# Two-layer trunk of feed-forward, RWKV and attention blocks

A Trainium2 kernel in Tile, and a series of changes to it. Each change is traced through the code, then its result is given.

The kernel keeps the residual `h` as eight `[P, T]` tiles in SBUF and runs `ffn1`, `mix` and `ffn2` for each of two layers. Weights arrive by DMA and are split by ScalarE and VectorE into a high and a low float32r part, which `mm3` and `prod` multiply in three PE matmuls per step; the feed-forward part shares products between blocks through `P1`, `P2`, `T3` and `T4`. In `mix`, Python generators for projections, two `rwkv` head pairs and attention are interleaved, and each `rwkv` works on chunks of 64 steps with head `e` and chunk `c` placed in partition halves so that small matmuls run side by side. PSUM tiles use four tags with two one-bank slots each. The framework derives the waits from tile accesses; `behind` and `issue_after` add further order edges.

## The inputs

The reference program's inputs, by name, type and shape:

~~~text
x: float32 [1, 512, 1024]
c: float32 [1, 1024]
w_ada: float32 [2, 1024, 9216]
b_ada: float32 [2, 9216]
g_ffn1: float32 [2, 1024]
w_ffn1_in: float32 [2, 1024, 5632]
w_ffn1_out: float32 [2, 2816, 1024]
g_mix: float32 [2, 1024]
w_mix_in: float32 [2, 1024, 2560]
w_mix_out: float32 [2, 1024, 1024]
att_q_gain: float32 [2, 64]
att_k_gain: float32 [2, 64]
att_sinks: float32 [2, 8]
rwkv_mu: float32 [2, 1024]
rwkv_w0: float32 [2, 256]
rwkv_w_w2: float32 [2, 64, 256]
rwkv_a0: float32 [2, 256]
rwkv_a_w2: float32 [2, 64, 256]
rwkv_g_w2: float32 [2, 128, 256]
rwkv_k_k: float32 [2, 256]
rwkv_k_a: float32 [2, 256]
rwkv_r_k: float32 [2, 4, 64]
rwkv_gn_w: float32 [2, 256]
rwkv_gn_b: float32 [2, 256]
conv_w: float32 [2, 3, 256]
g_ffn2: float32 [2, 1024]
w_ffn2_in: float32 [2, 1024, 5632]
w_ffn2_out: float32 [2, 2816, 1024]
~~~

## The kernel

This version passes the check below. Parts that the changes do not touch are left out, as marked.

~~~python
import math
from contextlib import ExitStack, contextmanager, nullcontext
import concourse.bass as bass
import concourse.tile as tile
from concourse import mybir
from concourse._compat import with_exitstack
F32 = mybir.dt.float32
F32R = mybir.dt.float32r
I32 = mybir.dt.int32
AF = mybir.ActivationFunctionType
ALU = mybir.AluOpType
AXL = mybir.AxisListType
ORDER = mybir.DependencyInfo(mybir.DependencyClass.Sync, mybir.DependencyReason.DATA)
P = 128
D = 1024
T = 512
L = 2
KD = D // P
FF = 2816
NF = FF // P
EPS = 1e-6
GN_EPS = 64e-5
NB = T // P
CH = 64
NC = T // CH
HB = math.exp(-0.5) / 2
BASE = 16
PAD = 26
GAP = 448
GROUPS = ((0, 12), (12, 22))
RWKV_WORK, ATT_WORK, FILL_WORK = 30.5, 15.2, 129.6
def _columns(spec):
    cols, n = {}, 0
    for name, w in spec:
        cols[name] = (n, n + w)
        n += w
    return cols, n
PAR, NPAR = _columns((
# ... lines 39 to 42 left out
CON, NCON = _columns((
    ("ident", P), ("bones", P), ("su", CH), ("iu", CH), ("diag", CH),
    ("lev0", CH), ("lev1", CH), ("i64", CH), ("mc", P), ("mp", P), ("mq", P),
))
@with_exitstack
def trunk_kernel(ctx, tc, ins, out, layers=L, phases=("ffn1", "mix", "ffn2")):
    nc = tc.nc
    PSUM = bass.MemoryType.PSUM
    const = ctx.enter_context(tc.tile_pool(name="const", bufs=1))
    small_ = ctx.enter_context(tc.tile_pool(name="small", bufs=2))
    hp_ = ctx.enter_context(tc.tile_pool(name="hres", bufs=1))
    wp = ctx.enter_context(tc.tile_pool(name="wp", bufs=3))
    hn0 = ctx.enter_context(tc.tile_pool(name="hn0", bufs=2))
    hnp = ctx.enter_context(tc.tile_pool(name="hnp", bufs=2 * KD - 2))
    hnp.tile([P, GAP // 4], F32, name="gap", tag="gap", bufs=1)
    sp = ctx.enter_context(tc.tile_pool(name="sp", bufs=2))
    ps = ctx.enter_context(tc.tile_pool(name="ps", bufs=4, space=PSUM))
    dram = ctx.enter_context(tc.tile_pool(name="dram", bufs=1, space=bass.MemoryType.DRAM))
    tt, stt, ts = nc.vector.tensor_tensor, nc.vector.scalar_tensor_tensor, nc.vector.tensor_scalar
    act, mm = nc.scalar.activation, nc.tensor.matmul
    def E(name="e", dt=F32):
        return sp.tile([P, T], dt, name=name, tag="e", bufs=4)
    BANKS = ("mm", "r0", "r1", "x")
    turn = [0]
    def psum(shape, name, tag="x"):
        return ps.tile(shape, F32, name=name, tag=tag, bufs=2)
    def psmm(tags=("mm",)):
        turn[0] += 1
        return psum([P, T], "ps_mm", tags[turn[0] % len(tags)])
    def mm3(acc, w, k, x, sl, start, stop):
        wH, wL, xH, xL = w[0][:, k], w[1][:, k], x[0][:, sl], x[1][:, sl]
        mm(acc, wH, xH, start=start, stop=False)
        mm(acc, wH, xL, start=False, stop=False)
        mm(acc, wL, xH, start=False, stop=stop)
    def mm6(acc, w, k, x, start, stop):
        for n, (a, b) in enumerate(((0, 0), (0, 1), (1, 0))):
            for sl in HALVES:
                mm(acc[:, sl], w[a][:, k], x[b][:, sl], start=start and n == 0 and sl is HALVES[0], stop=stop and n == 2, skip_group_check=True)
    def split(hi, lo, src):
        nc.scalar.copy(hi, src)
        nc.vector.tensor_sub(lo, src, hi.bitcast(F32))
    def rows_of(k, names):
        pool = hnp if k else hn0
        return tuple(pool.tile([P, T], F32R, name=n, tag="hn") for n in names)
    ALL = slice(0, T)
    HALVES = (slice(0, T // 2), slice(T // 2, T))
    rows = (slice(0, CH), slice(CH, P))
    cT = const.tile([P, KD], F32, name="cT")
    nc.sync.dma_start(cT, ins["cT"])
    con = const.tile([P, NCON], F32, name="con")
    nc.sync.dma_start(con[:, :P], ins["con"][:, :P])
    h = []
    for i in range(KD):
        t = hp_.tile([P, T], F32, name=f"h{i}")
        nc.sync.dma_start(t, ins["xT"][i])
        h.append(t)
    par = const.tile([P, L, NPAR], F32, name="par")
    nc.sync.dma_start(par, ins["par"])
    const.tile([P, PAD], F32, name="pad")
    cact = const.tile([P, KD], F32, name="cact")
    act(cact, cT, AF.Silu)
    ones_f = sp.tile([P, P], F32, name="ones_f", tag="e", bufs=4)
    nc.vector.memset(ones_f, 1.0)
    ones_r = const.tile([P, P], F32R, name="ones_r")
    nc.scalar.copy(ones_r, ones_f)
    ones = ones_r.bitcast(F32)
    zero = const.tile([P, CH], F32, name="zero")
    nc.vector.memset(zero, 0.0)
    vals = {}
    for name, v in (("eps", EPS), ("eps64", 64 * EPS), ("gneps", GN_EPS), ("nhb", -HB)):
        t = const.tile([P, 1], F32, name=f"v_{name}")
        nc.vector.memset(t, v)
        vals[name] = t
    def prm(l, name):
        a, b = PAR[name]
        return par[:, l, a:b]
    def cst(name):
        a, b = CON[name]
        return con[:, a:b]
    def rep(name, n):
        a = cst(name)
        return a.unsqueeze(1).to_broadcast([P, n, a.shape[1]])
    def rep2(name, n):
        a = cst(name)
        return a.unsqueeze(1).unsqueeze(1).to_broadcast([P, 2, n, a.shape[1]])
    mod = {}
    ada_turn = [0]
    todo = [(l, i, k) for l in range(layers) for i in range(9) for k in range(KD)][2 * KD :]
    def ada_dot(out_, w, crep):
        stt(w, w, 1.0, crep, ALU.mult, ALU.mult, accum_out=out_)
    def ada_crep(pool):
        c = pool.tile([P, D], F32, name="crep", tag="crep", bufs=1)
        nc.sync.dma_start(c, ins["crep"])
        act(c, c, AF.Silu)
        return c
    def ada_steps(pool, crep, n, behind=None):
        cols = []
        for l, i, k in todo[:n]:
            ada_turn[0] += 1
            w = pool.tile([P, D], F32, name="wada", tag=("first", "third", "sum1")[ada_turn[0] % 3], bufs=1)
            nc.gpsimd.dma_start(w, ins["wadaT"][l, i, k])
            cols.append(w)
        with tc.issue_after(behind.ins) if behind else nullcontext():
            for m, (w, (l, i, k)) in enumerate(zip(cols, todo)):
                if (l, i) not in mod:
                    mod[l, i] = const.tile([P, KD], F32, name=f"mod{l}_{i}")
# ... lines 149 to 154 left out
    def ada_until(pool, crep, l, i):
        while todo and todo[0] <= (l, i, KD - 1):
            ada_steps(pool, crep, 1)
    def new_ss():
        return sp.tile([P, T], F32, name="ss", tag="ss")
    def add_ss(ss, i, sl=ALL):
        if ss is None:
            return
        if i == 0:
            act(ss[:, sl], h[0][:, sl], AF.Square)
        else:
            sq = square(i, sl)
            tt(ss[:, sl], ss[:, sl], sq, ALU.add)
    def square(i, sl):
        sq = E("sq")[:, sl]
        act(sq, h[i][:, sl], AF.Square)
        return sq
    def norm(l, g, ish, isc, ss):
        hn = [rows_of(k, ("hnH", "hnL")) for k in range(KD)]
        gm = small_.tile([P, KD], F32, name="gmod", tag="gmod")
        rstd = {}
        def scale(ks=slice(0, KD)):
            stt(gm[:, ks], mod[l, isc][:, ks], 1.0, prm(l, g)[:, ks], ALU.add, ALU.mult)
        def stats(sl, sqs):
            pt = psum([P, 2], "ps_ss")
            for b in range(2):
                cols = slice(b * P, (b + 1) * P)
                parts = [ss[:, sl][:, cols]] + [sq[:, cols] for sq in sqs]
                for n, x in enumerate(parts):
                    mm(pt[:, b : b + 1], x, ones[:, :1], start=n == 0, stop=n == len(parts) - 1)
            r = E("rstd")[:, :2]
            act(r, pt, AF.Sqrt, bias=vals["eps"], scale=1.0 / D)
            nc.vector.reciprocal(r, r)
            rstd[sl.start] = r
        def spread(sl):
            r, pt = rstd[sl.start], psum([P, T // 2], "ps_rstd", "r0" if sl.start else "x")
            for b in range(2):
                mm(pt[:, b * P : (b + 1) * P], r[:, b : b + 1].to_broadcast([P, P]), cst("ident"), start=True, stop=True)
            rstd[sl.start] = pt
        queue = []
        def apply(sl, ks):
            for i in ks:
                a, sh = hn[i][0][:, sl], mod[l, ish][:, i : i + 1]
                t = E("hn_t")[:, : T // 2]
                stt(t, h[i][:, sl], gm[:, i : i + 1], rstd[sl.start], ALU.mult, ALU.mult)
                queue.append((i, sl, t, sh, act(a, t, AF.Identity, bias=sh)))
                if len(queue) > 1:
                    low()
        def low():
            i, sl, t, sh, a = queue.pop(0)
            return a, stt(hn[i][1][:, sl], t, sh, hn[i][0][:, sl].bitcast(F32), ALU.add, ALU.subtract)
        return hn, scale, stats, spread, apply, low
    loads = []
    def load_w(src, n=KD, raw=None, pair=None):
        w = raw or wp.tile([P, KD, P], F32, name="wraw", tag="wraw", bufs=2)
        wH, wL = pair or (wp.tile([P, KD, P], F32R, name=x, tag=x, bufs=4) for x in ("wH", "wL"))
        loads.append(nc.sync.dma_start(w[:, :n], src))
        split(wH[:, :n], wL[:, :n], w[:, :n])
        return wH, wL
    @contextmanager
    def behind_all(marks):
        with ExitStack() as stack:
            for m in marks:
                stack.enter_context(tc.issue_after(m.ins))
            yield
    def projector(srcs, hn, tags, pts=None, ahead=0, ready=None):
        ws, marks = ready or ([], ())
        def fetch(n):
            with behind_all(marks):
                ws.extend(load_w(s) for s in srcs[len(ws) : n])
# ... lines 225 to 244 left out
    def residual(pt, i, gate, ss, sl=ALL):
        done = stt(h[i][:, sl], pt, gate[:, i : i + 1], h[i][:, sl], ALU.mult, ALU.add)
        add_ss(ss, i, sl)
        return done
    def last_residual(pt, i, gate, ss, sl):
        residual(pt, i, gate, None, sl)
        return None if ss is None else square(i, sl)
    HAND = {mybir.EngineType.DVE, mybir.EngineType.Activation}
# ... lines 253 to 255 left out
        def run(pt, seq, sl, first, at=()):
            for n, (w, k, x) in enumerate(seq):
                mm3(pt, w, k, x, sl, first and n == 0, n == len(seq) - 1)
                for m, f in at:
                    if m == n:
                        f()
        def half(i, pt, sl):
            return last_residual(pt, i, gate, ss, sl)
        def bank():
            return psmm(BANKS[1:3])[:, : T // 2]
# ... lines 266 to 290 left out
    def ffn(l, w_in, w_pair, w_out, hn, im, ss, need, then, ready, first=None):
        H2 = T // 2
        lo_, hi_ = HALVES
        with tc.tile_pool(name="act", bufs=1) as ap_:
            com = {n: tuple(ap_.tile([P, 4, H2], F32R, name=x, tag="com", bufs=8) for x in ("comH", "comL")) for n in ("P1", "P2", "T3", "T4")}
            ap_.tile([P, (512 - GAP) // 4], F32, name="gap", tag="gap")
# ... lines 297 to 299 left out
            def flush():
                for f in waiting:
                    done[0] = f()
                waiting.clear()
            def hl(w):
                pair = tuple(wp.tile([P, KD, P], F32R, name=x, tag=x, bufs=4) for x in ("wH", "wL"))
                split(*pair, w)
                return pair
            def raw(src, tag=None):
                w = (ap_.tile if tag else wp.tile)([P, KD, P], F32, name=tag or "wraw", tag=tag or "wraw", bufs=1 if tag else 2)
                with tc.issue_after(after[0].ins) if after[0] else nullcontext():
                    nc.sync.dma_start(w, src)
                return w
            def plus(w, src):
                nc.gpsimd.dma_start(w, src, accum_op=ALU.add)
            def new_x(p):
                X = tuple(ap_.tile([P, 2, T], F32R, name=x, tag="act", bufs=12) for x in ("actH", "actL"))
                for i in range(2):
                    xs[2 * p + i] = tuple(x[:, i] for x in X)
                return X
            rows_, sums = [], {}
            def whole(n):
                for k in (2 * n, 2 * n + 4):
                    x = ap_.tile([P, 2, T], F32, name="x", tag="act", bufs=12)
                    for i in range(2):
                        tt(x[:, i], *(t.bitcast(F32) for t in hn[k + i]), ALU.add)
                    rows_.append(x)
            def combine(name):
# ... lines 328 to 330 left out
                q = sums["P2"] if name == "T4" else ap_.tile([P, 4, H2], F32, name="q", tag=tags[name], bufs=1)
                sums[name] = q
                for n in range(2):
                    x1, x2, y = rows_[2 * n], rows_[2 * n + 1], q[:, 2 * n : 2 * n + 2]
                    if name == "P1":
                        tt(y, x1[:, :, lo_], x1[:, :, hi_], ALU.subtract)
                    elif name == "P2":
                        stt(y, x2[:, :, hi_], -1.0, sums["P1"][:, 2 * n : 2 * n + 2], ALU.mult, ALU.subtract)
                    elif name == "T3":
                        tt(y, x2[:, :, hi_], x1[:, :, hi_], ALU.subtract)
                    else:
                        stt(y, y, -1.0, x2[:, :, lo_], ALU.mult, ALU.subtract)
                split(*com[name], q)
            P1, P2, T3, T4 = ([tuple(t[:, k] for t in com[n]) for k in range(4)] for n in ("P1", "P2", "T3", "T4"))
            B11, B21, B22 = ([tuple(t[:, sl] for t in hn[k0 + k]) for k in range(4)] for k0, sl in ((0, lo_), (4, lo_), (4, hi_)))
            def prod(pt, w, x, start, parts=(0, 1)):
                for i in parts:
                    for k in range(4):
                        wH, wL = (t[:, 4 * i + k] for t in w)
                        mm(pt[:, i], wH, x[k][0], start=start and i + k == 0, stop=False, skip_group_check=True)
                        mm(pt[:, i], wH, x[k][1], start=False, stop=False, skip_group_check=True)
                        last = mm(pt[:, i], wL, x[k][0], start=False, stop=k == 3, skip_group_check=True)
                return last
            def put(X, sl, x):
                nc.scalar.copy(X[0][:, :, sl], x)
                return tt(X[1][:, :, sl], x, X[0][:, :, sl].bitcast(F32), ALU.subtract)
            def pair_in(p):
                A = lambda g, kh: w_pair[l, p, g, kh]
                turns = ("r0", "r1") if p % 2 else ("r1", "r0")
                pD, pF, pG = (psum([P, 2, H2], n, t) for n, t in zip(("ps_d", "ps_f", "ps_g"), ("mm",) + turns))
                X = new_x(p)
                half_ = lambda n: E(n).rearrange("p (i t) -> p i t", i=2)
                S = raw(A(1, 0), ("sum0", "sum1")[p % 2])
                plus(S, A(1, 1))
                prod(pF, hl(S), P1, True)
                up = half_("up")
                nc.scalar.copy(up, pF)
                a11 = raw(A(0, 0), "first")
                prod(pD, hl(a11), B11, True)
                s1 = half_("s1")
                copied = nc.scalar.copy(s1, pD)
                tt(S, S, a11, ALU.add)
                alone = p == n_first == 2
                if alone:
                    a12 = raw(A(0, 1))
                    right = hl(a12)
                    front = prod(pG, right, B21, True, (0,))
                flush()
                with tc.issue_after(copied.ins) if alone else nullcontext():
                    second = hl(S)
                with tc.issue_after(front.ins) if alone else nullcontext():
                    middle = prod(pD, second, P2, False)
                s2 = half_("s2")
                nc.scalar.copy(s2, pD)
                if alone:
                    with tc.issue_after(middle.ins):
                        back = prod(pG, right, B21, False, (1,))
                else:
                    a12 = raw(A(0, 1))
                    back = prod(pG, hl(a12), B21, True)
                gate = half_("gate")
                tt(gate, pG, s1, ALU.add)
# ... lines 393 to 395 left out
                plus(S3, A(1, 0))
                prod(pD, hl(S3), T3, False)
                tt(up, pD, up, ALU.add)
                with tc.issue_after(back.ins) if alone else nullcontext():
                    prod(pF, hl(S), B22, False)
                tt(s2, pF, s2, ALU.add)
                act(s2, s2, AF.Silu)
                tt(up, s2, up, ALU.mult)
                put(X, hi_, up)
                def rest():
                    prod(pD, hl(raw(A(1, 1))), T4, False)
                    tt(gate, pD, gate, ALU.mult)
                    return put(X, lo_, gate)
                waiting.append(rest)
            turn_ = [0]
            def pieces(i, j0, j1, spare=False):
                n = (j1 - j0) // 2
                for k0 in (j0, j0 + n):
                    turn_[0] += spare
                    w = ap_.tile([P, KD, P], F32, name="wraw", tag="sum0", bufs=1) if spare and turn_[0] % 3 == 0 else None
                    yield k0, n, load_w(w_out[l, i, :, k0 : k0 + n], n, w)
            turns_ = (9, 11, 12, 13, 14, 15) if n_first == 4 else (0, 1, 2, 3, 4, 5)
            when = dict(zip(turns_, (0, 1, "P1", "P2", "T3", "T4")))
            beside = lambda m: m in when and (combine if type(when[m]) is str else whole)(when[m])
            crep = ada_crep(ap_) if n_first == 4 else None
            for g, (j0, j1) in enumerate(GROUPS):
                for p in range(j0 // 2, j1 // 2):
                    if p < n_first:
                        X = new_x(p)
                        for j in (2 * p, 2 * p + 1):
# ... lines 426 to 429 left out
                            act(s, pg, AF.Silu)
                            stt(s, s, -1.0, pu, ALU.mult, ALU.mult)
                            nc.scalar.copy(xs[j][0], s)
                            behind = tt(xs[j][1], s, xs[j][0].bitcast(F32), ALU.subtract)
                            beside(2 * j + 1)
                            if n_first == 4:
                                ada_steps(ap_, crep, (0, 0, 4, 4, 0, 3, 0, 0)[j], behind)
                    else:
                        after[0] = None if g or p > n_first + 1 else loads[-2]
# ... lines 439 to 443 left out
                if todo and not crep:
                    with tc.issue_after(loads[-1].ins):
                        crep = ada_crep(ap_)
                if g == 0:
                    cg = small_.tile([P, KD], F32, name="cg", tag="cg")
# ... lines 449 to 465 left out
            raws = [ap_.tile([P, KD, P], F32, name="wraw", tag="com", bufs=8) for _ in range(8)]
            seqs, own = [], (("sum1", "sum0"), ("third", "first"))
            for i in (KD - 2, KD - 1):
                seq = []
                for m in range(2):
                    pair = None if i < KD - 1 else tuple(ap_.tile([P, KD, P], F32R, name=x, tag=t, bufs=1) for x, t in zip(("wH", "wL"), own[m]))
# ... lines 472 to 480 left out
    def mix(l, hn, ss, mp, then, ready):
        wi, wo1, wo2 = ins["wmi"], ins["wmo1"], ins["wmo2"]
        def small(name, w, bufs=2):
            return mp.tile([P, w], F32, name=name, tag=name, bufs=bufs)
        def pair(name):
            return rows_of(name != "y4", (name + "H", name + "L"))
        def S(q, name, shape=(P, T)):
            return mp.tile(list(shape), F32, name=f"{name}{q}", tag=f"s{q}", bufs=8)
        def U(q, name, shape):
            return mp.tile(shape, F32, name=f"{name}{q}", tag=f"u{q}", bufs=4)
        def EQ(q, name):
            return mp.tile([P, T], F32, name=name, tag=f"e{q}", bufs=2)
        def EA(name):
            return mp.tile([P, T], F32, name=name, tag="ea", bufs=3)
        def A(name):
            return mp.tile([P, T], F32, name=name, tag="att", bufs=2)
        def headsum(src, name, tag="x"):
            pt = psum([P, T], name, tag)
            mm(pt, cst("bones"), src, start=True, stop=True)
            return pt
        def behind(m, other):
            if other is not None:
                tc.add_manual_dep(m.ins, other.ins.name, ORDER, reason="neighbours on the array run together")
        chunks = lambda t: t.rearrange("p (c t) -> p c t", t=CH)
        blocks = lambda t: t.rearrange("p (b c) -> p b c", c=P)
        lw = mp.tile([P, 2 * P], F32, name="lw", tag="lw")
        nc.sync.dma_start(lw, ins["lora"][l])
        mu, cwp = prm(l, "mu"), prm(l, "cw")
        cm = small_.tile([P, KD], F32, name="cm", tag="cg")
# ... lines 510 to 513 left out
        def shifted(pt, j, z):
            act(z, pt, AF.Copy, scale=got["om"][:, j : j + 1])
            stt(z[:, 1:], pt[:, : T - 1], mu[:, j : j + 1], z[:, 1:], ALU.mult, ALU.add)
            return z
        def products():
            tiles = projector([wi[l, n] for n in range(20)], hn, ("mm",), ready=ready)
            def tile_():
                pt = None
                while pt is None:
                    pt = next(tiles)
                    if pt is None:
                        yield
                return pt
# ... lines 527 to 549 left out
            V = blocks(A("V"))
            nc.scalar.copy(V, pv)
            qr = mp.tile([P, 4, T], F32, name="qr", tag="qr")
# ... lines 553 to 581 left out
            gd = shifted((yield from tile_()), 7, mp.tile([P, T], F32, name="gd", tag="gd"))
# ... lines 583 to 586 left out
            for q in range(2):
# ... lines 588 to 593 left out
                cv = mp.tile([P, T], F32, name="conv_y", tag="cv", bufs=1) if q == 0 else EA("conv_y")
# ... lines 595 to 617 left out
            for i in (6, 7):
                hl = tuple(mp.tile([P, KD, P], F32R, name=x, tag="u0", bufs=4) for x in ("wH", "wL"))
# ... lines 620 to 626 left out
        def rwkv(q):
            R = f"r{q}"
# ... lines 629 to 632 left out
            with tc.manual_schedule(engines={mybir.EngineType.PE}):
                for sl in HALVES:
                    for pt, r in ((pw, rows[0]), (pa, rows[1])):
                        mm(pt[:, sl], lw[r, cw], lo[r, sl], start=True, stop=True, skip_group_check=True)
            yield 1.7
# ... lines 638 to 660 left out
            kk = S(q, "kk")
            stt(kk, k_[q], kp, rn, ALU.mult, ALU.mult)
            t = EQ(q, "k2")
            ts(t, a_, -1.0, prm(l, "ka")[:, c1], ALU.add, ALU.mult)
            k2 = k_[q]
            stt(k2, t, 1.0, k2, ALU.add, ALU.mult)
            bo = S(q, "bonus")
            stt(bo, r_[q], prm(l, "rk")[:, c1], k2, ALU.mult, ALU.mult)
            pb = headsum(bo, "ps_bo", R)
            yield 0.9
            AR = U(q, "AR", [P, 2, NC, CH])
            tt(AR[:, 0, :, 1:], chunks(Pt)[:, :, : CH - 1], chunks(kk)[:, :, 1:], ALU.mult)
            nc.vector.tensor_copy(AR[:, 0, :, 0], chunks(kk)[:, :, 0])
            be = a_
            tt(be, kk, a_, ALU.mult)
            tt(be, be, iP, ALU.mult)
            tt(AR[:, 1], chunks(r_[q]), chunks(Pt), ALU.mult)
            ka = iP
            tt(ka, k2, iP, ALU.mult)
            other = tt(bo, pb, v_[q], ALU.mult)
            def pairs(src, name, other):
                M = U(q, name, [P, 2, NB, 2, CH])
                pts = [psum([P, NB, 2, CH], "ps_c", R) for _ in range(2)]
                with tc.manual_schedule(engines={mybir.EngineType.PE}):
                    for b in range(NB):
                        for e in range(2):
                            for c in range(2):
                                n = 2 * b + c
                                m = mm(pts[e][rows[c], b], src[rows[e], n * CH : (n + 1) * CH], AR[rows[e], :, n], start=True, stop=True)
                                behind(m, other)
                msk = con[:, CON["su"][0] : CON["iu"][1]].unsqueeze(1).to_broadcast([P, NB, 2 * CH])
                for e in range(2):
                    other = tt(M[:, e].rearrange("p b a t -> p b (a t)"), pts[e].rearrange("p b a t -> p b (a t)"), msk, ALU.mult)
                yield 1.4
                return M, other
            B_, other = yield from pairs(be, "B", other)
            LT = B_[:, :, :, 0]
            dl = dram.tile([P, 2 * NB, CH], F32, name="dl", tag=f"dl{q}", bufs=2)
            nc.sync.dma_start(dl[rows[0]], LT[rows[0]].rearrange("p e b t -> p (e b) t"))
            for e in range(2):
                nc.sync.dma_start(dl[rows[1], (1 - e) * NB : (2 - e) * NB], LT[rows[1], e])
            NM = CH // BASE
            NT = 2 * NM * 2 * NB
            square = lambda t: t[:NT, : BASE * BASE].rearrange("p (t u) -> p t u", u=BASE)
            G = square(EQ(q, "G"))
            for c in range(2):
                for m in range(NM):
                    n = (c * NM + m) * 2 * NB
                    p0 = c * CH + m * BASE
                    src = dl[p0 : p0 + BASE, :, m * BASE : (m + 1) * BASE]
                    nc.sync.dma_start(G[n : n + 2 * NB], src.rearrange("r n t -> n r t"))
            V_ = square(EQ(q, "inv"))
            nc.gpsimd.memset(V_, 0.0)
            nc.gpsimd.memset(V_.rearrange("p t u -> p (t u)")[:, :: BASE + 1], 1.0)
            for s in range(BASE - 1):
                n = BASE - 1 - s
                t = mp.tile([NT, BASE * BASE // 4], F32, name="elim", tag=f"el{q}")[:, : n * (s + 1)].rearrange("p (t u) -> p t u", u=s + 1)
                tt(t, G[:, s, s + 1 :].unsqueeze(2).to_broadcast([NT, n, s + 1]), V_[:, s : s + 1, : s + 1].to_broadcast([NT, n, s + 1]), ALU.mult)
                tt(V_[:, s + 1 :, : s + 1], V_[:, s + 1 :, : s + 1], t, ALU.subtract)
            di = dram.tile([2 * NM, 2 * NB, BASE, BASE], F32, name="di", tag=f"di{q}", bufs=2)
            nc.sync.dma_start(di.rearrange("m n t u -> (m n) t u"), V_)
            C_ = EQ(q, "C")[:, : 2 * NB * BASE].rearrange("p (n u) -> p n u", u=BASE)
            for m in range(2 * NM):
                nc.sync.dma_start(C_[m * BASE : (m + 1) * BASE], di[m].rearrange("n t u -> t n u"))
            AX = U(q, "AX", [P, 2, NB, 2, CH])
            def tmajor(src, name):
                pt = psum([P, NB, P], name, R)
                for b in range(NB):
                    nc.tensor.transpose(pt[:, b], src[:, b * P : (b + 1) * P], cst("ident"))
                return pt
            def tcopy(src, name):
                t = blocks(S(q, name))
                nc.scalar.copy(t, tmajor(src, "ps_" + name))
                return t
            def quads(name, one, w=CH):
                pts = [psum([P, NB, w], name, R) for _ in range(2)]
                with tc.manual_schedule(engines={mybir.EngineType.PE}):
                    for b in range(NB):
                        for e in range(2):
                            for c in range(2):
                                out_, k, lhs, rhs = one(e, b, c)
                                mm(pts[k][rows[out_], b], lhs, rhs, start=True, stop=True)
                return pts
            def ident(k):
                return cst("ident")[rows[k], rows[k]]
            K_, other = yield from pairs(ka, "K", other)
            pt = tmajor(v_[q], "ps_vN").rearrange("p b (e d) -> p (b e) d", e=2)
            mv = small(f"mv{q}", 2 * NB)
            nc.vector.tensor_reduce(mv, pt, AXL.X, ALU.add)
            vN = S(q, "vN")
            stt(vN.rearrange("p (b d) -> p b d", d=CH), mv.unsqueeze(2).to_broadcast([P, 2 * NB, CH]), -1.0 / CH, pt, ALU.mult, ALU.add)
            vN = blocks(vN)
            yield 0.4
            for k, px in enumerate(quads("ps_xv", lambda e, b, c: (c ^ e, c, K_[rows[c], e, b, 0], vN[rows[c], b, rows[e]]))):
                nc.scalar.copy(AX[:, k, :, 1], px)
            yield 1.3
            for e, pt in enumerate(quads("ps_ta", lambda e, b, c: (c ^ e, e, AR[rows[e], 0, 2 * b + c], ident(e)))):
                for r in range(2):
                    nc.scalar.copy(AX[rows[r], r ^ e, :, 0], pt[rows[r]])
            yield 0.4
            beN = tcopy(be, "beN")
            yield 0.4
            kaN = tcopy(ka, "kaN")
            yield 0.4
            T_ = S(q, "T", (P, 2, NB, CH))
            TT = S(q, "TT", (P, 2, NB, CH))
            T4 = T_.rearrange("p e b (m u) -> p (e b) m u", u=BASE)
            msk = cst("diag").rearrange("p (m u) -> p m u", u=BASE).unsqueeze(1).to_broadcast([P, 2 * NB, NM, BASE])
            tt(T4, C_.unsqueeze(2).to_broadcast([P, 2 * NB, NM, BASE]), msk, ALU.mult)
            def flip():
                for k, pt in enumerate(quads("ps_T", lambda e, b, c: (c ^ e, c, T_[rows[c], c ^ e, b], ident(c)))):
                    nc.scalar.copy(TT[:, k], pt)
            flip()
            yield 1.0
            X = S(q, "X", (P, 2, NB, CH))
            for lev in range(2):
                for k, px in enumerate(quads("ps_x", lambda e, b, c: (c ^ e, c, LT[rows[c], e, b], T_[rows[c], c ^ e, b]))):
                    tt(X[:, k], px, rep(f"lev{lev}", NB), ALU.mult)
                yield 1.3
                if lev == 0:
                    for k, p1 in enumerate(quads("ps_t", lambda e, b, c: (c, c ^ e, TT[rows[c ^ e], c, b], X[rows[c ^ e], c, b]))):
                        tt(T_[:, k], T_[:, k], p1, ALU.subtract)
                    yield 1.3
                    flip()
                    yield 1.0
                else:
                    p2 = psum([P, 2, NB, CH], "ps_tt", R)
                    with tc.manual_schedule(engines={mybir.EngineType.PE}):
                        for k in range(2):
                            for b in range(NB):
                                for r in rows:
                                    mm(p2[r, k, b], X[r, k, b], TT[r, k, b], start=True, stop=True)
                    tt(TT, TT, p2, ALU.subtract)
                    yield 1.3
            Wn = AX.rearrange("p e b a t -> p e b (a t)")
            pts = quads("ps_w2", lambda e, b, c: (c, c ^ e, TT[rows[c ^ e], c, b], Wn[rows[c ^ e], c, b]), P)
            for k, pt in enumerate(pts):
                other = nc.scalar.mul(Wn[:, k], pt, -1.0)
            yield 2.2
            GT = chunks(S(q, "GT"))
            N = chunks(S(q, "N"))
            pgs = [psum([P, 2, NB, CH], "ps_gn", R) for _ in range(2)]
            ce = [(c, e) for c in range(2) for e in range(2)]
            with tc.manual_schedule(engines={mybir.EngineType.PE}):
                for b in range(NB):
                    for c, e in ce:
                        m = mm(pgs[c][rows[e], 0, b], Wn[rows[c], c ^ e, b, :CH], beN[rows[c], b, rows[e]], start=True, stop=True)
                        behind(m, other)
                    for c, e in ce:
                        mm(pgs[c][rows[e], 1, b], kaN[rows[c], b, rows[e]], vN[rows[c], b, rows[e]], start=True, stop=False)
                    for c, e in ce:
                        mm(pgs[c][rows[e], 1, b], beN[rows[c], b, rows[e]], Wn[rows[c], c ^ e, b, CH:], start=False, stop=True)
            for c, pg in enumerate(pgs):
                tt(GT[:, c::2], pg[:, 0], rep("i64", NB), ALU.add)
                other = tt(N[:, c::2], pg[:, 1], pc[:, c::2].unsqueeze(2).to_broadcast([P, NB, CH]), ALU.mult)
            yield 2.2
            St = S(q, "St", (P, NC, CH))
            nc.vector.tensor_copy(St[:, 1], N[:, 0])
            RT = S(q, "RT")
            y = S(q, "y")
            pos = [psum([P, 2, NB, CH], "ps_o", R) for _ in range(2)]
            with tc.manual_schedule(engines={mybir.EngineType.PE}):
                for b in range(NB):
                    for c, e in ce:
                        m = mm(pos[c][rows[e], 0, b], Wn[rows[c], c ^ e, b, :CH], B_[rows[c], e, b, 1], start=True, stop=True)
                        behind(m, other)
                    for c, e in ce:
                        mm(pos[c][rows[e], 1, b], Wn[rows[c], c ^ e, b, CH:], B_[rows[c], e, b, 1], start=True, stop=False)
                    for c, e in ce:
                        mm(pos[c][rows[e], 1, b], vN[rows[c], b, rows[e]], K_[rows[c], e, b, 1], start=False, stop=True)
            for c, po in enumerate(pos):
                tt(chunks(RT)[:, c::2], po[:, 0], AR[:, 1, c::2], ALU.add)
                nc.scalar.copy(chunks(y)[:, c::2], po[:, 1])
            yield 2.2
            for c in range(1, NC - 1):
                pt = psum([P, CH], "ps_s", R)
                for e in range(2):
                    mm(pt[rows[e]], GT[rows[e], c], St[rows[e], c], start=True, stop=True)
                stt(St[:, c + 1], pt, pc[:, c : c + 1], N[:, c], ALU.mult, ALU.add)
                yield 0.6
            pt = psum([P, NC, CH], "ps_ys", R)
            for c in range(1, NC):
                for e in range(2):
                    mm(pt[rows[e], c], St[rows[e], c], RT[rows[e], c * CH : (c + 1) * CH], start=True, stop=True)
            tt(chunks(y)[:, 1:], chunks(y)[:, 1:], pt[:, 1:], ALU.add)
            yield 1.2
# ... lines 847 to 851 left out
            nc.vector.reciprocal(rs, rs)
            stt(y, y, prm(l, "gnw")[:, c1], rs, ALU.mult, ALU.mult)
            stt(y, y, prm(l, "gnb")[:, c1], bo, ALU.add, ALU.add)
            yield 0.9
            if q == 0:
                got["gw"] = mp.tile([P, 2 * P], F32, name="gw", tag="lw")
                nc.sync.dma_start(got["gw"], ins["gw2"][l])
            pg = psum([P, T], "ps_g", R)
            mm(pg, got["gw"][:, cw], got["gd"], start=True, stop=True)
# ... lines 861 to 863 left out
        def attention():
            kt, V, qr, rq = got["kt"], got["V"], got["qr"], got["rq"]
            snk = prm(l, "sinks").rearrange("p (i g) -> p g i", g=2)
            def scores(b):
                qs = slice(b * P, (b + 1) * P)
                both = [mp.tile([P, 4, P], F32, name="Sc", tag="Sc", bufs=2) for _ in range(2)]
# ... lines 870 to 872 left out
                for i0 in (0, 2):
                    pts = [psum([P, 2, 2, P], "ps_sc") for _ in range(2)]
                    with tc.manual_schedule(engines={mybir.EngineType.PE}):
                        for i in range(2):
                            for g, pt in enumerate(pts):
                                if b:
                                    m = mm(pt[:, i].rearrange("p a c -> p (a c)"), qr[rows[g], i0 + i, qs], kt[rows[g], (b - 1) * P : (b + 1) * P], start=True, stop=True)
                                else:
                                    m = mm(pt[:, i, 1], qr[rows[g], i0 + i, qs], kt[rows[g], qs], start=True, stop=True)
                                behind(m, free[0])
                    for Sc, pt in zip(both, pts):
                        if b:
                            nc.scalar.copy(Sc[:, i0 : i0 + 2], pt[:, :, 0])
                        free[0] = nc.vector.copy_predicated(Sc[:, i0 : i0 + 2], rep("mq", 2).bitcast(I32), pt[:, :, 1])
                    yield 1.0
                for g, Sc in enumerate(both):
                    softmax(b, g, Sc)
                return both
# ... lines 891 to 907 left out
            def turned(b, Sc):
                pt = psum([P, 4, P], "ps_pt")
                for i in range(4):
                    nc.tensor.transpose(pt[:, i], Sc[:, i], cst("ident"))
                both = []
                for name, src in (("mc", b), ("mp", b - 1))[: 1 + (b > 0)]:
                    t = E("p" + name)
                    made[0] = tt(t.rearrange("p (i q) -> p i q", q=P), pt, rep(name, 4), ALU.mult)
                    both.append((t, src))
                return both
# ... lines 918 to 932 left out
        prod = products()
        live, waiting = {}, {"rwkv0": lambda: rwkv(0), "rwkv1": lambda: rwkv(1), "att": attention}
        left, fill, credit = 2 * RWKV_WORK + ATT_WORK, FILL_WORK, 0.0
        more = True
        def product_step():
            nonlocal fill, credit, more
            step = next(prod, "end")
            more = step != "end"
            if step is None:
                credit -= 0.65
                fill -= 0.65
            else:
                credit = min(credit, 0.0)
# ... lines 946 to 965 left out
        raws = mp.tile([P, 2, KD, P], F32, name="wraw", tag="qr")
# ... lines 967 to 980 left out
    def normed(n, ss):
        l, p = seq[n]
        g, im = what[p]
        return norm(l, g, im, im + 1, ss)
    def begin(pool):
# ... lines 986 to 988 left out
        col = {n: pool.tile([P, KD], F32, name=n, tag=n) for n in ("sc", "sh", "gb", "gm0", "sh0")}
        stt(col["gb"], bsc, 1.0, g1, ALU.add, ALU.mult)
        wa, wf, ws = {}, [], []
        def fetch(m):
            for n in (0, 2):
                w = pool.tile([P, 2, D], F32, name="wada", tag="wada", bufs=8)
                nc.sync.dma_start(w, ins["wa0"][m, :, n : n + 2])
                wa[m, n], wa[m, n + 1] = w[:, 0], w[:, 1]
        def fetch_w():
            j, g = divmod(len(wf), 2)
            w = pool.tile([P, KD, P], F32, name="wfirst", tag="wfirst", bufs=4)
            nc.sync.dma_start(w, ins["w1i"][0, j, g])
            wf.append(w)
        def split_w(n):
            pair = tuple(wp.tile([P, KD, P], F32R, name=x, tag=x, bufs=4) for x in ("wH", "wL"))
            split(*pair, wf[n])
            ws.append(pair)
        def scales(m):
            for n in range(2):
                k = slice(2 * m + n, 2 * m + n + 1)
                ada_dot(col["sc"][:, k], wa[m, n], crep)
                stt(col["gm0"][:, k], col["sc"][:, k], g1[:, k], col["gb"][:, k], ALU.mult, ALU.add)
        def shifts(m):
            k0, k1 = (slice(2 * m + n, 2 * m + n + 1) for n in range(2))
            ada_dot(col["sh"][:, k0], wa[m, 2], crep)
            tt(col["sh0"][:, k0], col["sh"][:, k0], bsh[:, k0], ALU.add)
            pt = psum([P, 1], "ps_ada")
            for k in range(KD):
                mm(pt, wa[m, 3][:, k * P : (k + 1) * P], cact[:, k : k + 1], start=k == 0, stop=k == KD - 1)
            tt(col["sh0"][:, k1], pt, bsh[:, k1], ALU.add)
        def normed(k):
            z = E("z")
            tt(z, h[k], rstd, ALU.mult)
            x = E("hn_t")
            act(x, z, AF.Identity, bias=col["sh0"][:, k : k + 1], scale=col["gm0"][:, k : k + 1])
            split(*hn[k], x)
        pw = psum([P, T], "ps_warm", "r1")
        wide = ones_r.unsqueeze(1).to_broadcast([P, 4, P])
        def warm(n):
            for _ in range(n):
                mm(pw.rearrange("p (a b) -> p a b", b=P), ones_r, wide, start=True, stop=True)
        warm(3)
        crep = pool.tile([P, D], F32, name="crep", tag="crep")
# ... lines 1032 to 1053 left out
        r = pool.tile([P, NB], F32, name="rstd_t", tag="rstd_t")
# ... lines 1055 to 1085 left out
    with tc.tile_pool(name="first", bufs=1) as fp:
        hn, first = begin(fp)
    ready = None
    for n, (l, p) in enumerate(seq):
# ... lines 1090 to 1092 left out
        def then():
            if nss is None:
                return [lambda *_: None] * 5
            nhn, scale, *steps = normed(n + 1, nss)
            nxt.append(nhn)
            scale()
            l2, p2 = seq[n + 1]
            if p2 == "mix":
                srcs = [ins["wmi"][l2, k] for k in range(4)]
            else:
                srcs = [ins["w1i" if p2 == "ffn1" else "w2i"][l2, *divmod(k, 2)] for k in range(4)]
            return steps + [lambda k, raw: ws.append(load_w(srcs[k], KD, raw))]
        if p == "mix":
            with tc.tile_pool(name="mix", bufs=1) as mp:
# ... lines 1107 to 1145 left out
    def cols(v, n):
        return v.reshape(L, n, P).transpose(2, 0, 1)
    def twice(v):
        return np.concatenate([v, v], axis=1).T[:, :, None]
# ... lines 1150 to 1159 left out
    def lower(k, u, v):
        return (u >> (k + 1) == v >> (k + 1)) & ((u >> k) & 1 == 1) & ((v >> k) & 1 == 0)
# ... lines 1162 to 1166 left out
def kernel(**inputs):
    import numpy as np
    import concourse.bacc as bacc
    from concourse.bass_utils import run_bass_kernel_spmd
    arrays = {"in_" + k: v for k, v in lay_out({k: np.asarray(v) for k, v in inputs.items()}).items()}
    nc = bacc.Bacc("TRN2", target_bir_lowering=False, num_devices=1)
    ins = {k[3:]: nc.dram_tensor(k, v.shape, mybir.dt.from_np(v.dtype), kind="ExternalInput").ap() for k, v in arrays.items()}
    out = nc.dram_tensor("out", (KD, P, T), F32, kind="ExternalOutput").ap()
    with tile.TileContext(nc) as tc:
        trunk_kernel(tc, ins, out)
    res = run_bass_kernel_spmd(nc, [arrays], core_ids=[0])
    return np.ascontiguousarray(res.results[0]["out"].reshape(D, T).T)[None]
~~~

## The check

Each version is built for the chip and then run in the instruction-level simulator with its race detector on. The run must end, and the outputs must be finite and agree with the reference within bounds. A version can fail by a data race (a PSUM bank conflict among them), a semaphore race, a deadlock, NaN or inf, wrong values, a read of memory that it has not written, or a refusal by the build. The simulator fills memory that was never written with NaN and refuses most reads of bytes that still belong to an earlier tile. Tile gives a tile its slot at its first write; tiles of one tag take their slots in the order in which the code first writes them, while other ready work may be reordered; a deadlock over slots is found when the kernel is built.

## Change 1, to the kernel above

~~~diff
--- before.py
+++ after.py
@@ -809,7 +809,7 @@
                     for c, e in ce:
                         mm(pgs[c][rows[e], 1, b], kaN[rows[c], b, rows[e]], vN[rows[c], b, rows[e]], start=True, stop=False)
                     for c, e in ce:
-                        mm(pgs[c][rows[e], 1, b], beN[rows[c], b, rows[e]], Wn[rows[c], c ^ e, b, CH:], start=False, stop=True)
+                        mm(pgs[c][rows[e], 1, b], beN[rows[c], b, rows[e]], Wn[rows[c], e, b, CH:], start=False, stop=True)
             for c, pg in enumerate(pgs):
                 tt(GT[:, c::2], pg[:, 0], rep("i64", NB), ALU.add)
                 other = tt(N[:, c::2], pg[:, 1], pc[:, c::2].unsqueeze(2).to_broadcast([P, NB, CH]), ALU.mult)
@@ -822,10 +822,10 @@
             with tc.manual_schedule(engines={mybir.EngineType.PE}):
                 for b in range(NB):
                     for c, e in ce:
-                        m = mm(pos[c][rows[e], 0, b], Wn[rows[c], c ^ e, b, :CH], B_[rows[c], e, b, 1], start=True, stop=True)
+                        m = mm(pos[c][rows[e], 0, b], Wn[rows[c], e, b, :CH], B_[rows[c], e, b, 1], start=True, stop=True)
                         behind(m, other)
                     for c, e in ce:
-                        mm(pos[c][rows[e], 1, b], Wn[rows[c], c ^ e, b, CH:], B_[rows[c], e, b, 1], start=True, stop=False)
+                        mm(pos[c][rows[e], 1, b], Wn[rows[c], e, b, CH:], B_[rows[c], e, b, 1], start=True, stop=False)
                     for c, e in ce:
                         mm(pos[c][rows[e], 1, b], vN[rows[c], b, rows[e]], K_[rows[c], e, b, 1], start=False, stop=True)
             for c, po in enumerate(pos):
~~~

In `rwkv`, the second index of `Wn` becomes `e` instead of `c ^ e` in the second `Wn` product into `pgs` and in both `Wn` products into `pos`. Two things are to be checked: whether `Wn[rows[c], e, b]` holds head `e` of chunk `c` as the `ps_w2` loop lays `Wn` out, and whether `beN`, `B_` and `Wn` meet with the same head in each product.

In the `ps_w2` call, `one` returns `(c, c ^ e, ...)`, so head `e` of chunk `c` lands in `pts[c ^ e][rows[c], b]`. Its operand `Wn[rows[c ^ e], c, b]` is where `ps_xv` and `ps_ta` put that head and chunk. The copy `nc.scalar.mul(Wn[:, k], pt, -1.0)` keeps k = c ^ e. Head `e` of chunk `c` therefore stands at `Wn[rows[c], c ^ e, b]`. For c = 0 that is index `e`; for c = 1 it is 1 - e, so `Wn[rows[1], e, b]` holds head 1 - e.

`beN[rows[c], b, rows[e]]` holds the columns of head `e`, and `pairs` fills `B_[rows[c], e, b, 1]` from `src[rows[e], ...]` and `AR[rows[e], :, n]`, also head `e`. With c = 1 each changed product now multiplies one head by the other. `N` is wrong in chunks 1, 3, 5 and 7, as are the `pos[1]` sums behind `RT` and `y`, and `St` carries the wrong `N` onward. All blocks stay 64 wide and written, so the kernel runs to its end with wrong outputs.

Verdict: it gives wrong values.

Result: the version gave wrong values.

~~~text
output 0 (1, 512, 1024): relative error 3.450e-01 (under 2e-2 is asked for); farthest at (0, 252, 396): -6.986818313598633 for -2.309363842010498
~~~

## Change 2, to the kernel above

This one passes the check and is taken as given; a later change starts from it.

~~~diff
--- before.py
+++ after.py
@@ -28,7 +28,7 @@
 PAD = 26
 GAP = 448
 GROUPS = ((0, 12), (12, 22))
-RWKV_WORK, ATT_WORK, FILL_WORK = 30.5, 15.2, 129.6
+RWKV_WORK, ATT_WORK, FILL_WORK = 29.8, 15.2, 129.6
 def _columns(spec):
     cols, n = {}, 0
     for name, w in spec:
@@ -732,14 +732,14 @@
                 t = blocks(S(q, name))
                 nc.scalar.copy(t, tmajor(src, "ps_" + name))
                 return t
-            def quads(name, one, w=CH):
+            def quads(name, one, other, w=CH):
                 pts = [psum([P, NB, w], name, R) for _ in range(2)]
                 with tc.manual_schedule(engines={mybir.EngineType.PE}):
                     for b in range(NB):
                         for e in range(2):
                             for c in range(2):
                                 out_, k, lhs, rhs = one(e, b, c)
-                                mm(pts[k][rows[out_], b], lhs, rhs, start=True, stop=True)
+                                behind(mm(pts[k][rows[out_], b], lhs, rhs, start=True, stop=True), other)
                 return pts
             def ident(k):
                 return cst("ident")[rows[k], rows[k]]
@@ -748,13 +748,13 @@
             mv = small(f"mv{q}", 2 * NB)
             nc.vector.tensor_reduce(mv, pt, AXL.X, ALU.add)
             vN = S(q, "vN")
-            stt(vN.rearrange("p (b d) -> p b d", d=CH), mv.unsqueeze(2).to_broadcast([P, 2 * NB, CH]), -1.0 / CH, pt, ALU.mult, ALU.add)
+            centred = stt(vN.rearrange("p (b d) -> p b d", d=CH), mv.unsqueeze(2).to_broadcast([P, 2 * NB, CH]), -1.0 / CH, pt, ALU.mult, ALU.add)
             vN = blocks(vN)
             yield 0.4
-            for k, px in enumerate(quads("ps_xv", lambda e, b, c: (c ^ e, c, K_[rows[c], e, b, 0], vN[rows[c], b, rows[e]]))):
+            for k, px in enumerate(quads("ps_xv", lambda e, b, c: (c ^ e, c, K_[rows[c], e, b, 0], vN[rows[c], b, rows[e]]), centred)):
                 nc.scalar.copy(AX[:, k, :, 1], px)
             yield 1.3
-            for e, pt in enumerate(quads("ps_ta", lambda e, b, c: (c ^ e, e, AR[rows[e], 0, 2 * b + c], ident(e)))):
+            for e, pt in enumerate(quads("ps_ta", lambda e, b, c: (c ^ e, e, AR[rows[e], 0, 2 * b + c], ident(e)), None)):
                 for r in range(2):
                     nc.scalar.copy(AX[rows[r], r ^ e, :, 0], pt[rows[r]])
             yield 0.4
@@ -767,21 +767,22 @@
             T4 = T_.rearrange("p e b (m u) -> p (e b) m u", u=BASE)
             msk = cst("diag").rearrange("p (m u) -> p m u", u=BASE).unsqueeze(1).to_broadcast([P, 2 * NB, NM, BASE])
             tt(T4, C_.unsqueeze(2).to_broadcast([P, 2 * NB, NM, BASE]), msk, ALU.mult)
-            def flip():
-                for k, pt in enumerate(quads("ps_T", lambda e, b, c: (c ^ e, c, T_[rows[c], c ^ e, b], ident(c)))):
-                    nc.scalar.copy(TT[:, k], pt)
-            flip()
+            def flip(other):
+                for k, pt in enumerate(quads("ps_T", lambda e, b, c: (c ^ e, c, T_[rows[c], c ^ e, b], ident(c)), other)):
+                    last = nc.scalar.copy(TT[:, k], pt)
+                return last
+            flip(None)
             yield 1.0
             X = S(q, "X", (P, 2, NB, CH))
             for lev in range(2):
-                for k, px in enumerate(quads("ps_x", lambda e, b, c: (c ^ e, c, LT[rows[c], e, b], T_[rows[c], c ^ e, b]))):
-                    tt(X[:, k], px, rep(f"lev{lev}", NB), ALU.mult)
+                for k, px in enumerate(quads("ps_x", lambda e, b, c: (c ^ e, c, LT[rows[c], e, b], T_[rows[c], c ^ e, b]), None)):
+                    made = tt(X[:, k], px, rep(f"lev{lev}", NB), ALU.mult)
                 yield 1.3
                 if lev == 0:
-                    for k, p1 in enumerate(quads("ps_t", lambda e, b, c: (c, c ^ e, TT[rows[c ^ e], c, b], X[rows[c ^ e], c, b]))):
-                        tt(T_[:, k], T_[:, k], p1, ALU.subtract)
+                    for k, p1 in enumerate(quads("ps_t", lambda e, b, c: (c, c ^ e, TT[rows[c ^ e], c, b], X[rows[c ^ e], c, b]), made)):
+                        made = tt(T_[:, k], T_[:, k], p1, ALU.subtract)
                     yield 1.3
-                    flip()
+                    flip(made)
                     yield 1.0
                 else:
                     p2 = psum([P, 2, NB, CH], "ps_tt", R)
@@ -790,10 +791,10 @@
                             for b in range(NB):
                                 for r in rows:
                                     mm(p2[r, k, b], X[r, k, b], TT[r, k, b], start=True, stop=True)
-                    tt(TT, TT, p2, ALU.subtract)
+                    made = tt(TT, TT, p2, ALU.subtract)
                     yield 1.3
             Wn = AX.rearrange("p e b a t -> p e b (a t)")
-            pts = quads("ps_w2", lambda e, b, c: (c, c ^ e, TT[rows[c ^ e], c, b], Wn[rows[c ^ e], c, b]), P)
+            pts = quads("ps_w2", lambda e, b, c: (c, c ^ e, TT[rows[c ^ e], c, b], Wn[rows[c ^ e], c, b]), made, P)
             for k, pt in enumerate(pts):
                 other = nc.scalar.mul(Wn[:, k], pt, -1.0)
             yield 2.2
~~~

## Change 3, to the kernel above

~~~diff
--- before.py
+++ after.py
@@ -396,8 +396,7 @@
                 plus(S3, A(1, 0))
                 prod(pD, hl(S3), T3, False)
                 tt(up, pD, up, ALU.add)
-                with tc.issue_after(back.ins) if alone else nullcontext():
-                    prod(pF, hl(S), B22, False)
+                prod(pF, hl(S), B22, False)
                 tt(s2, pF, s2, ALU.add)
                 act(s2, s2, AF.Silu)
                 tt(up, s2, up, ALU.mult)
~~~

The `tc.issue_after(back.ins)` block around `prod(pF, hl(S), B22, False)` in `pair_in` is removed, so that call stands bare when `alone` holds. Two things are to be checked: whether data dependencies alone keep `pF` and `pG` correct if these matmuls precede `back`, and whether the four `wH` and `wL` slots are released in an order that lets every later `hl` proceed.

`pF` and `pG` are `[P, 2, H2]` in float32: 512 values, one 2 KiB bank each. At `p == 2`, `turns` is `("r1", "r0")`, so their tags and banks differ. The Trainium skill's PSUM page states that a first-flag matmul clears bits only in its own bank, so `front` leaves `pF` alone. The `B22` call passes `start` as False and adds to the `P1` product. Tracked accesses of `pF` place it after `nc.scalar.copy(up, pF)` and before `tt(s2, pF, s2, ALU.add)`. `back` touches neither those bytes nor that bank, so either order gives the same sums, and `tt(gate, pG, s1, ALU.add)` still waits for `back`.

Each of `wH` and `wL` has four slots. Pairs are written for `P1`, `a11`, `right`, `second`, `S3` and `B22`. The `P1` and `B11` products free the first two without needing a later pair, so the last two can be split while `right` is held. `back` frees `right` after `middle`, which needs `second` and `front`. None of them needs the `B22` pair, so no circle forms.

Verdict: it passes the check.

Result: the version passed the check.

## Change 4, on top of change 2

~~~diff
--- before.py
+++ after.py
@@ -28,7 +28,7 @@
 PAD = 26
 GAP = 448
 GROUPS = ((0, 12), (12, 22))
-RWKV_WORK, ATT_WORK, FILL_WORK = 29.8, 15.2, 129.6
+RWKV_WORK, ATT_WORK, FILL_WORK = 30.5, 15.2, 129.6
 def _columns(spec):
     cols, n = {}, 0
     for name, w in spec:
~~~

The constant `RWKV_WORK` goes from 29.8 to 30.5, while the `behind` edges in `quads` stay. Two things are to be checked: whether the order of `products`, `rwkv` and `attention` steps that `left`, `fill` and `credit` produce lets every tag's slots be released in time, and whether each entry of `got` is made before a generator reads it.

`left` starts as `2 * RWKV_WORK + ATT_WORK`, now 76.2, beside `fill` at 129.6 and `credit` at 0.0. These are the numbers of the kernel printed at the top, which is given as passing. The `yield` values in `rwkv` are also that kernel's, and `product_step` still subtracts 0.65. The generators are therefore resumed in that kernel's order, and tiles of each tag are first written in that order. Only the `behind` edges differ. `centred` and the `made` of `tt(TT, TT, p2, ALU.subtract)` write tiles that all their held matmuls read anyway. The `made` before `ps_t` reads the sums of `ps_x`, and the one before the second `flip` reads those of `ps_t`. Each edge points to an instruction that needs no later PE group, so the two slots of `R` are released as the text requires.

`got["gw"]` is set where `q == 0` and read by `mm(pg, got["gw"][:, cw], got["gd"], ...)`. Entries of `got` are made while Python steps the generators. The edges add no step, and the sequence of `next` calls equals the printed kernel's, so each entry exists at its reader.

Verdict: it passes the check.

Result: the version passed the check.

## Change 5, to the kernel above

~~~diff
--- before.py
+++ after.py
@@ -696,9 +696,7 @@
             B_, other = yield from pairs(be, "B", other)
             LT = B_[:, :, :, 0]
             dl = dram.tile([P, 2 * NB, CH], F32, name="dl", tag=f"dl{q}", bufs=2)
-            nc.sync.dma_start(dl[rows[0]], LT[rows[0]].rearrange("p e b t -> p (e b) t"))
-            for e in range(2):
-                nc.sync.dma_start(dl[rows[1], (1 - e) * NB : (2 - e) * NB], LT[rows[1], e])
+            nc.sync.dma_start(dl, LT.rearrange("p e b t -> p (e b) t"))
             NM = CH // BASE
             NT = 2 * NM * 2 * NB
             square = lambda t: t[:NT, : BASE * BASE].rearrange("p (t u) -> p t u", u=BASE)
~~~

The three DMAs that store `LT` into `dl`, with the `e` blocks of `rows[1]` exchanged, become one DMA that stores all partitions in `e` order. Two things are to be checked: whether the block order that reaches `T_` through `G`, `di` and `C_` matches the index `c ^ e` used on `T_`, and whether the single DMA fills every element of `dl` that the `G` loads read.

`LT[rows[c], e, b]` is head `e` of chunk half `c`. The new DMA stores it at block `e * NB + b` of `dl` for both halves. The loads into `G` keep that block number as the row within each group of `2 * NB` = 8 partitions, `di` keeps it as its second index, and `C_` as its first free index. `T4` views `T_` as `(e b)`, so `T_[rows[c], e, b]` receives the inverted diagonal blocks of head `e`. The readers use another index: `flip` takes `T_[rows[c], c ^ e, b]`, and `ps_x` multiplies `LT[rows[c], e, b]` by `T_[rows[c], c ^ e, b]`. For c = 0 they agree. For c = 1 the index is 1 - e, so head `e` of every odd chunk uses the other head's inverse. `TT` inherits this, and `ps_w2` applies it to `Wn`.

`dl` has 128 by 8 by 64 elements, and `LT` rearranged has the same, so the one DMA writes all that the `G` loads read; those loads wait on the tile `dl`. No unwritten byte is read, and the fault appears only as wrong values in the outputs.

Verdict: it gives wrong values.

Result: the version gave wrong values.

~~~text
output 0 (1, 512, 1024): relative error 9.662e-02 (under 2e-2 is asked for); farthest at (0, 213, 371): 2.620133638381958 for 0.12458798289299011
~~~

## Change 6, on top of change 4

~~~diff
--- before.py
+++ after.py
@@ -396,8 +396,7 @@
                 plus(S3, A(1, 0))
                 prod(pD, hl(S3), T3, False)
                 tt(up, pD, up, ALU.add)
-                with tc.issue_after(back.ins) if alone else nullcontext():
-                    prod(pF, hl(S), B22, False)
+                prod(pF, hl(S), B22, False)
                 tt(s2, pF, s2, ALU.add)
                 act(s2, s2, AF.Silu)
                 tt(up, s2, up, ALU.mult)
~~~

In `pair_in`, the product of `hl(S)` and `B22` into `pF` is no longer wrapped in `tc.issue_after(back.ins)`. Two things are to be checked: whether the `wH` and `wL` slots held by `right` and by the later `hl` pairs can all be released under any PE order now allowed, and whether the accumulation in `pF` is right whichever of it and `back` runs first.

`wH` and `wL` have `bufs=4`. The printed lines of the `alone` path write pairs for the `P1` product, for `a11`, for `right`, for `second`, for `S3` and for `B22`. The `P1` and `B11` products free two slots and read no later pair, so the `S3` and `B22` pairs can be written while `right` is held. If the `B22` matmuls then stand ahead of `back` on the PE, they wait for their own split, which needs neither `back` nor the slot of `right`. `back` follows `middle`, which follows `second` and `front`, all written before. No release thus needs a pair that waits for the slot it frees, and no circle closes.

Each `prod` with both parts issues 2 × 4 × 3 = 24 matmuls. In the `P1` call only the first has `start` set; in the `B22` call none has, so it adds to `pF`. `pF` fills a bank of tag `r1` and `pG` one of tag `r0`, and `back` itself also sets no `start`. The reads by `nc.scalar.copy(up, pF)` and `tt(s2, pF, s2, ALU.add)` are ordered by their accesses to `pF`, so both PE orders give the same sum.

Verdict: it passes the check.

Result: the version passed the check.
